# A change to a kernel

A Trainium2 kernel in raw Bass. Each change is traced through the code before it is run; then its result is given, and at the end why.

## The inputs

From the reference program:

~~~python
D_MODEL = 2048
BATCH = 1
SEQ = 512
DEPTH = 1
DEC_BATCH = 8
DEC_SEQ = 4
PAST_LEN = 2048
PAGE_SIZE = 128
EPS = 1e-6
D_RNN = D_MODEL // 2
LRU_BLOCKS = 16
LRU_BLOCK_W = D_RNN // LRU_BLOCKS
CONV_W = 4
LRU_C = 8.0
MLA_HEADS = 16
Q_LORA = D_MODEL // 4
KV_LORA = D_MODEL // 8
NOPE_DIM = 128
ROPE_DIM = 64
V_DIM = 128
ROPE_THETA = 10000.0
Q_BLOCK = 128
MEM_TOKENS = 256
MEM_HEADS = 4
MEM_HEAD_DIM = D_MODEL // 8
N_BRANCH = 3
PEER_HEADS = 8
PEER_KEYS = 128
PEER_EXPERTS = PEER_KEYS * PEER_KEYS
PEER_KEY_DIM = 128
PEER_TOPK = 16
PEER_BLOCK = 128
kernel_name = "hybrid_rglru_mla_mem_peer_step"
~~~

The reference program's inputs, by name, type and shape:

~~~text
x_prompt: float32 [1, 512, 2048]
x_sample: float32 [8, 4, 2048]
cache_mla_ckv: float32 [160, 128, 256]
cache_mla_krope: float32 [160, 128, 64]
cache_mem_k: float32 [8, 256, 4, 256]
cache_mem_v: float32 [8, 256, 4, 256]
state_lru_h: float32 [8, 1024]
state_lru_conv: float32 [8, 3, 1024]
page_table: int32 [8, 16]
mem_prompt: float32 [1, 256, 2048]
g_mix: float32 [2048]
w_in: float32 [2048, 10048]
conv_w: float32 [4, 1024]
conv_b: float32 [1024]
w_rec_a: float32 [16, 64, 64]
b_rec_a: float32 [1024]
w_rec_x: float32 [16, 64, 64]
b_rec_x: float32 [1024]
lru_lambda: float32 [1024]
w_o_lru: float32 [1024, 2048]
g_q_a: float32 [512]
w_q_b: float32 [512, 16, 192]
g_kv_a: float32 [256]
w_kv_b: float32 [256, 16, 256]
w_o_mla: float32 [2048, 2048]
g_mem: float32 [2048]
w_mem_k: float32 [2048, 4, 256]
w_mem_v: float32 [2048, 4, 256]
w_o_mem: float32 [1024, 2048]
w_out: float32 [2048, 2048]
g_ffn: float32 [2048]
w_peer_query: float32 [2048, 8, 2, 128]
peer_sub_keys: float32 [8, 2, 128, 128]
peer_u: float32 [16384, 2048]
peer_v: float32 [16384, 2048]
g_final: float32 [2048]
~~~

## The kernel

This version passes the check below. Parts that the changes do not touch are left out, as marked.

~~~python
from contextlib import ExitStack
import numpy as np
import concourse.bass as bass
from concourse import mybir
F32 = mybir.dt.float32
U32 = mybir.dt.uint32
I32 = mybir.dt.int32
ALU = mybir.AluOpType
ACT = mybir.ActivationFunctionType
AX = mybir.AxisListType
ds = bass.ds
P = 128
D = 2048
SETUP = 16 * 11
KD = D // P
SEQ = 512
NB = 8
NS = 4
SAMP = NB * NS
T = SEQ + SAMP
HALF = T // 2
NRNN = 8
MLA_H = 16
ROPE = 64
PAGES = 16
PAST = PAGES * P
MEM = 256
MEM_H = 4
PH = 8
TOPK = 16
EPS = 1e-6
MLA_SCALE = (128 + 64) ** -0.5
MEM_SCALE = 256 ** -0.5
GELU_A = 0.044715
GELU_S = 0.7978845608028654
SLOT = 2048
NROWS = 4
DENSE = 2
EXPERTS = 128 * 128
TILES = {3: 128, 4: 32, 2: 128, 0: 128, 1: 128}
A_TILES, B_TILES = (3, 4), (0, 1, 2)
A_LO, A_N, B_N = 3 * P, P + SAMP, 3 * P
PAIRS = (3, 4, 2, 0, 1)
JOBS = (("u", 3), ("u", 4), ("v", 3), ("v", 4), ("u", 2), ("v", 2), ("v", 0), ("v", 1))
FINAL = (3, 4, 2, 0, 1)
ELEMS = {2: (0, 128), 0: (128, 256)}
HELD = 72
NBUF = 4
RING = 5
TILE = 2048
GR, QM, QA, CKV, KROPE, XR, NPROJ = 0, 8, 16, 20, 22, 23, 31
HT = 0
PROJ = HT + KD * T
OMLA = PROJ + (NPROJ + 1) * T
RINGAT = OMLA + KD * T
SCR = RINGAT + RING * SLOT
NSCR = 7032
ARENA = SCR + NSCR
MN = OMLA
MEMK = MN + KD * MEM
MEMV = MEMK + 8 * MEM
PROJ_ORDER = [XR + c for c in range(8)] + [GR + c for c in range(8)] + [QA, QA + 1, QA + 2, QA + 3, CKV, CKV + 1, KROPE] + [QM + c for c in range(8)]
def proj_pair(n):
    return n % 3 if n < 16 else (n + 1) % 2
class Count:
    def __init__(self, sem):
        self.sem, self.base, self.k, self.i, self.per = sem, 0, 0, None, 0
    def value(self):
        n = self.base + self.k
        return n if self.i is None else self.i * self.per + n
    def up(self, eng, ins):
        self.k += 1
        ins.then_inc(self.sem, 1)
        eng.wait_ge(self.sem, self.value())
    def enter(self, i, per):
        self.base += self.k
        self.k, self.i, self.per = 0, i, per
    def leave(self, n):
        assert self.k == self.per, (self.sem, self.k, self.per)
        self.base += n * self.per
        self.k, self.i = 0, None
class Stream:
    def __init__(self):
        self.n, self.last, self.landed, self.plan = 0, {}, [0] * RING, {}
# ... lines 85 to 87 left out
        before = [self.landed[s] for s in slots]
# ... lines 89 to 113 left out
PLAN = plan_stream()
STAGES = (("mla_v", 2), ("merge_a", 80), ("out_a", 16), ("query_a", 16), ("merge_b", 80), ("out_b", 16), ("query_b", 16))
FIRST, WEIGHTS = {}, 0
# ... lines 117 to 119 left out
def merge_tile(M):
    if M < 16:
        return FIRST["merge_a"] + 5 * M
    return FIRST["merge_b"] + 5 * (M - 16)
def idx_count(t, r):
    return 4 * PAIRS.index(t) + r // 32 + 1
def build(nc, A, O):
    with ExitStack() as ctx:
        def sb(name, shape, dt=F32):
            return ctx.enter_context(nc.sbuf_tensor(name, shape, dt))
        def sem(name):
            return ctx.enter_context(nc.semaphore(name))
# ... lines 132 to 137 left out
        psum = ctx.enter_context(nc.psum_tensor("psum", [P, 8, 512], F32))
# ... lines 139 to 145 left out
        NVEC = pos
# ... lines 147 to 150 left out
        def v(name, j=0, n=None):
            o, m = at[name]
            return vec[:, o + j:o + j + (n or m - j)]
        def region(off, *shape):
            n = int(np.prod(shape))
            r = arena[:, off:off + n]
            if len(shape) == 2:
                return r.rearrange("p (a b) -> p a b", a=shape[0])
            if len(shape) == 3:
                return r.rearrange("p (a b c) -> p a b c", a=shape[0], b=shape[1])
            return r
        def halves(ap):
            return ap.rearrange("p (a b) -> p a b", a=2)
# ... lines 164 to 177 left out
        W = SEQ + NB * 5
        T1, T2, T3, RA, RU = (region(S0 + 2048 + 576 + n * W, W) for n in range(5))
        LOUT = S0 + 2048 + 576 + 5 * W
# ... lines 181 to 234 left out
        TK = SCR + 2304 + 2 * D
        idx_3, idx_4 = region(TK, P).bitcast(U32), region(TK + P, P).bitcast(U32)
        w_a = region(TK + 2 * P, 2, P)
        idx_s, w_s = region(TK + 4 * P, SAMP).bitcast(U32), region(TK + 4 * P + SAMP, SAMP)
        steps = region(TK + 4 * P + 2 * SAMP, TOPK)
        tsum_a = region(TK + 4 * P + 2 * SAMP + TOPK, 2 * PH)
        assert TK + 4 * P + 2 * SAMP + TOPK + 2 * PH <= SCR + NSCR
        acts_3, atmp_3 = ones[:, :], pages[:, :].bitcast(F32)
        acts_s, atmp_s, gather4 = newmask[:, 0:32], newmask[:, 32:64], newmask[:, 64:96]
        x1_b = region(0, 3, D)
        hf_b = region(PROJ, 3, D)
# ... lines 246 to 251 left out
        BK = PROJ + 3 * D
# ... lines 253 to 262 left out
        def kept_scores(t, u):
            n = 16 * t + u
            return kept[:, n, :] if n < 26 else kept_rest[:, n - 26, :]
        BX = 3 * D
# ... lines 267 to 277 left out
        IDX = {3: idx_3, 4: idx_4, 0: idx_b[:, 0, :], 1: idx_b[:, 1, :], 2: idx_b[:, 2, :]}
        WT = {3: w_a[:, 0, :], 4: w_a[:, 1, :], 0: w_b[:, 0, :], 1: w_b[:, 1, :], 2: w_b[:, 2, :]}
        FIN = {3: lone, 4: x1_s, 0: x1_b[:, 0, :], 1: x1_b[:, 1, :], 2: x1_b[:, 2, :]}
        products = nc.dram_tensor("products", (DENSE * P * EXPERTS, 1), F32, kind="Internal").ap()
        product_cols = products.rearrange("(t p e) o -> p t (e o)", t=DENSE, p=P)
        x1_park = nc.dram_tensor("x1_park", (A_N, D), F32, kind="Internal").ap()
        hf4_park = nc.dram_tensor("hf4_park", (SAMP, D), F32, kind="Internal").ap()
        stage_idx = sb("stage_idx", [P, 16], U32)
        def three(ap):
            return ap.rearrange("p (a n) -> p a n", a=3)
        def four(ap):
            return ap.rearrange("p (a n) -> p a n", a=4)
        def merge_view(M, ap):
            return ap if M < 16 else three(ap)
        def gate(M, j):
            if M < 16:
                return region(SCR + (3 * (M % 2) + j) * A_N, A_N)
            return (proj, hT)[M % 2][:, 3 * j:3 * j + 3, A_LO:SEQ]
        def merge_bank(M, k):
            return psum[:, 2 + 3 * (M % 2) + k, 0:A_N if M < 16 else B_N]
        def gate_bank(M, j):
            return psum[:, (3 * M + j) % 2, 0:A_N if M < 16 else B_N]
        def pair(n):
            return psum[:, 2 * n:2 * n + 2, 0:HALF]
        S = {}
        def s(name):
            if name not in S:
                S[name] = sem(name)
            return S[name]
# ... lines 307 to 310 left out
        def _(sp_):
# ... lines 312 to 314 left out
            def tile(name, j, i, src, n=TILE):
                g = PLAN[name]
                if i is None:
                    eng.wait_ge(ring_used, RING + g["free"][j])
                else:
                    eng.wait_ge(ring_used, i * g["per"] + (RING + g["base"] + j + 1 - g["per"] + g["slack"]))
                eng.dma_start(slots[g["slots"][j]][:, 0:n], src).then_inc(ring_landed[g["slots"][j]], 16)
# ... lines 322 to 335 left out
            def weights(stage, i, src):
                n = FIRST[stage] + i
                if n >= 4:
                    eng.wait_ge(s("w_used"), n - 3)
                eng.dma_start(w_slots[n % 4], src).then_inc(ring_landed[n % 4], 16)
# ... lines 341 to 361 left out
            eng.wait_ge(s("y_stored"), 80)
        first_row, c = {}, 0
        for job in JOBS:
            first_row[job] = c
            c += TILES[job[1]]
        V0 = first_row["v", 2]
        assert V0 % NBUF == 0
        V_ROWS = len(v_rows)
        def place(c):
            if c < V0:
                return rows[c % NBUF], s(f"row_landed{c % NBUF}"), 16 * (c // NBUF + 1)
            r = c - V0
            before = V0 // NBUF if r % V_ROWS < NBUF else 0
            return v_rows[r % V_ROWS], s(f"row_landed{r % V_ROWS}"), 16 * (before + r // V_ROWS + 1)
        @block.gpsimd
        def _(pool):
# ... lines 378 to 395 left out
            for table, t in JOBS:
                if (table, t) == ("u", 4):
                    pool.wait_ge(s("idx_ready"), idx_count(4, 127))
                    for q in range(4):
                        pool.dma_start(idx_s[32 * q:32 * q + 32], idx_4[0:SAMP, 32 * q:32 * q + 32]).then_inc(s("spread"), 16)
                    pool.wait_ge(s("spread"), 128)
                if (table, t) == ("v", 4):
                    pool.wait_ge(s("w_a_ready"), 1)
                    for q in range(4):
                        pool.dma_start(w_s[32 * q:32 * q + 32], w_a[0:SAMP, 1, 32 * q:32 * q + 32]).then_inc(s("spread"), 16)
                n = TILES[t]
                e0, e1 = ELEMS.get(t, (0, 0)) if table == "v" else (0, 0)
                asked = e0
                idx = idx_s if t == 4 else IDX[t]
                for r in range(n):
                    c = first_row[table, t] + r
                    row, landed, _n = place(c)
                    if table == "u" and t != 4 and r % 32 == 0:
# ... lines 414 to 426 left out
                    if (table, t, r) == ("u", 3, 3):
                        pool.wait_ge(s("parked"), 48)
                        for q in range(4):
                            pool.dma_start(lone_s[32 * q:32 * q + 32], hf4_park.rearrange("p (k n) -> p k n", k=KD)).then_inc(s("spread"), 16)
                    if (table, t, r) == ("u", 4, 3):
                        pool.wait_ge(s("rows_used"), first_row["u", 4])
                        pool.dma_start(lone, x1_park[0:P]).then_inc(s("sum3_landed"), 16)
                    if (table, t, r) == ("v", 2, HELD):
# ... lines 435 to 446 left out
        def _(pe):
            mm = nc.tensor.matmul
            def use(name, j, i=None):
                g = PLAN[name]
                n = g["before"][j] + g["step"][j]
                pe.wait_ge(ring_landed[g["slots"][j]], n if i is None else i * g["step"][j] + n)
                return slots[g["slots"][j]]
            def spin(bank, n, width=512):
                for _ in range(n):
                    mm(psum[:, bank, 512 - width:512], ones[:, :], hT[:, 0, 0:width], start=True, stop=True)
            def cols(out, w, rhs, start, stop):
                for a in range(2):
                    last = mm(out[:, a, :], w, rhs[:, a * HALF:(a + 1) * HALF], start=start, stop=stop)
                return last
            def square_sums(name, nk, out, sq, width):
                for k in range(nk):
                    pe.wait_ge(s(name + "_squared"), k + 1)
                    for a, o in enumerate(out):
                        last = mm(o, ones[:, :], sq(k)[:, a * width:(a + 1) * width], start=(k == 0), stop=(k == nk - 1))
                    last.then_inc(s(name + "_summed"), 1)
# ... lines 467 to 470 left out
            def project(n):
                w = use(f"proj{n}", 0)
                if n >= 3:
                    stored = n - 2 if n < 17 else n - 1
                    pe.wait_ge(s("proj_stored"), stored + RING)
                for k in range(KD):
                    last = cols(pair(proj_pair(n)), w[:, k * P:(k + 1) * P], hT[:, k, :], k == 0, k == KD - 1)
                last.then_inc(ring_used, 1)
            def mem_sums(lo, hi):
                for k in range(lo, hi):
                    pe.wait_ge(s("mem_squared"), k + 1)
                    mm(psum[:, 6, 0:MEM], ones[:, :], mem_sq[k % 8], start=(k == 0), stop=(k == KD - 1)).then_inc(s("mem_summed"), 1)
            def lru_gates(c):
                pe.wait_ge(s("conv_done"), c + 1)
                if c >= 1:
                    pe.wait_ge(s("gate_tanh"), 2 * c)
                cols(pair(2), bd[:, c, :], proj[:, XR + c, :], True, True)
                cols(pair(3), bd[:, 8 + c, :], proj[:, XR + c, :], True, True).then_inc(s("gates_ready"), 1)
# ... lines 489 to 659 left out
            def turn_out(b):
                pe.wait_ge(s("smla_scaled"), b + 1)
                for c in range(2):
                    last = nc.tensor.transpose(psum[:, 7, 256 + 64 * c:320 + 64 * c], ob[:, c * P:(c + 1) * P], ident[0:64, 0:64])
                last.then_inc(s("smla_out_turned"), 1)
# ... lines 665 to 682 left out
                def weigh_pages(g):
                    pe.wait_ge(s("smla_pT"), 5 * b + g + 1)
                    if g == 0 and b >= 1:
                        pe.wait_ge(s("smla_stored"), b)
                    for j in range(4):
                        pg = 4 * g + j
                        last = mm(psum[0:64, 7, 0:256], spT[:, pg, :], page_buf[:, pg, 384:640], start=(pg == 0), stop=False)
                    last.then_inc(s("past_used"), 1)
# ... lines 691 to 706 left out
            def weight(n):
                pe.wait_ge(ring_landed[n % 4], PLAN["end"]["landed"][n % 4] + 16 * (n // 4 + 1))
                return w_slots[n % 4]
# ... lines 710 to 719 left out
            def merge(M):
                lo, hi = (A_LO, T) if M < 16 else (0, A_LO)
                first = merge_tile(M)
                def prod(w, off, src, k0, n, out, signal):
                    for k in range(n):
                        last = mm(out, w[:, (off + k) * P:(off + k + 1) * P], src[:, k0 + k, lo:hi], start=(k == 0), stop=(k == n - 1))
                    last.then_inc(signal, 1)
                w = weight(first)
                if M >= 1:
                    pe.wait_ge(s("gate_done"), 3 * M - 1)
                prod(w, 0, hT, 0, KD, gate_bank(M, 0), s("w_used"))
                w = weight(first + 1)
                if M >= 1:
                    pe.wait_ge(s("gate_done"), 3 * M)
                prod(w, 0, hT, 0, KD, gate_bank(M, 1), s("w_used"))
                w = weight(first + 2)
                if M >= 2:
                    pe.wait_ge(s("merge_step"), 5 * (M - 1))
                if M == 17:
                    pe.wait_ge(s("qT_stored"), 16)
                if M == 16:
                    pe.wait_ge(s("ranked"), 16)
                    pe.wait_ge(s("scores_kept"), 16)
                prod(w, 0, proj, GR, 8, merge_bank(M, 0), s("lru_ready"))
                prod(w, 8, proj, QM, 8, merge_bank(M, 1), s("w_used"))
                w = weight(first + 3)
                pe.wait_ge(s("gate_done"), 3 * M + 1)
                prod(w, 0, hT, 0, KD, gate_bank(M, 2), s("w_used"))
                w = weight(first + 4)
                prod(w, 0, omla, 0, KD, merge_bank(M, 2), s("w_used"))
            for M in range(16):
                merge(M)
            pe.wait_ge(s("merge_step"), 80)
            for n in range(4):
                for q in range(4):
                    w = weight(FIRST["out_a"] + 4 * n + q).rearrange("p (k n) -> p k n", k=4)
                    for ti, t in enumerate(A_TILES):
                        r = TILES[t]
                        if q == 0 and n >= 2:
                            pe.wait_ge(s("x1_stored"), 2 * (n - 2) + ti + 1)
                        for k in range(4):
                            last = mm(psum[0:r, 4 + 2 * (n % 2) + ti, :], merged_a[:, 4 * q + k, ti * P:ti * P + r], w[:, k, :],
                                      start=(q == 0 and k == 0), stop=(q == 3 and k == 3))
                    last.then_inc(s("w_used"), 1)
            for ti, (t, hf) in enumerate(((3, lone), (4, hf_4))):
                r = TILES[t]
                pe.wait_ge(s("hf_done"), ti + 1)
                for g in range(4):
                    u = 4 * ti + g
                    if u >= 2:
                        pe.wait_ge(s("hfT_stored"), u - 1)
                    for j in range(4):
                        last = nc.tensor.transpose(psum[:, 5 + u % 2, j * P:j * P + r], hf[0:r, (4 * g + j) * P:(4 * g + j + 1) * P], ident[0:r, 0:r])
                    last.then_inc(s("hf_turned"), 1)
            pe.wait_ge(s("hfT_stored"), 8)
            pe.wait_ge(s("keys_landed"), 16)
            for u in range(17):
                if u < 16:
                    w = weight(FIRST["query_a"] + u)
                    if u >= 2:
                        pe.wait_ge(s("qT_stored"), u - 1)
                    for k in range(KD):
                        last = mm(psum[:, 5 + u % 2, 0:A_N], w[:, k * P:(k + 1) * P], hfT_a[:, k, :], start=(k == 0), stop=(k == KD - 1))
                    last.then_inc(s("w_used"), 1)
                if u >= 1:
                    q = u - 1
                    pe.wait_ge(s("qT_stored"), q + 1)
                    if q >= 2:
                        pe.wait_ge(s("ranked"), q - 1)
                        pe.wait_ge(s("scores_kept"), q - 1)
                    for ti, t in enumerate(A_TILES):
                        r = TILES[t]
                        last = mm(psum[0:r, ((7, 2), (3, 4))[ti][q % 2], 0:P], qT_a[:, q % 2, ti * P:ti * P + r], keysT_a[:, q, :], start=True, stop=True)
                    last.then_inc(s("scored"), 1)
            for M in range(16, 32):
                merge(M)
            pe.wait_ge(s("merge_step"), 160)
            for n in range(4):
                for q in range(4):
                    w = weight(FIRST["out_b"] + 4 * n + q).rearrange("p (k n) -> p k n", k=4)
                    for t in B_TILES:
                        if q == 0 and n >= 2:
                            pe.wait_ge(s("x1_stored"), 8 + 3 * (n - 2) + t + 1)
                        for k in range(4):
                            last = mm(psum[:, 3 * (n % 2) + t, :], merged_b[:, 4 * q + k, t * P:(t + 1) * P], w[:, k, :],
                                      start=(q == 0 and k == 0), stop=(q == 3 and k == 3))
                    last.then_inc(s("w_used"), 1)
            pe.wait_ge(s("x1_stored"), 8 + 12)
            for t in B_TILES:
                pe.wait_ge(s("hf_done"), 2 + t + 1)
                for g in range(4):
                    u = 4 * t + g
                    if u >= 4:
                        pe.wait_ge(s("hfT_stored"), 8 + u - 3)
                    for j in range(4):
                        last = nc.tensor.transpose(psum[:, u % 4, j * P:(j + 1) * P], hf_b[:, t, (4 * g + j) * P:(4 * g + j + 1) * P], ident)
                    last.then_inc(s("hf_turned"), 1)
            pe.wait_ge(s("hfT_stored"), 8 + 12)
            pe.wait_ge(s("keys_landed"), 32)
            for u in range(17):
                if u < 16:
                    w = weight(FIRST["query_b"] + u)
                    if u >= 2:
                        pe.wait_ge(s("qT_stored"), 16 + u - 1)
                    for k in range(KD):
                        last = mm(psum[:, u % 2, 0:B_N], w[:, k * P:(k + 1) * P], hfT_b[:, k, :], start=(k == 0), stop=(k == KD - 1))
                    last.then_inc(s("w_used"), 1)
                if u >= 1:
                    q = u - 1
                    pe.wait_ge(s("qT_stored"), 16 + q + 1)
                    if q >= 2:
                        pe.wait_ge(s("ranked"), 16 + q - 1)
                        pe.wait_ge(s("scores_kept"), 16 + 2 * (q - 1))
                    for t in B_TILES:
                        last = mm(psum[:, (4 if t < 2 else 2) + q % 2, t * P:(t + 1) * P], qT_b[:, q % 2, t * P:(t + 1) * P], keysT_b[:, q, :], start=True, stop=True)
                    last.then_inc(s("scored"), 1)
            U_LANDED = [PLAN["end"]["landed"][j] + 16 * len(range(j, WEIGHTS, 4)) for j in range(4)]
            for n in range(256):
                b, k0 = n // 8, 2 * (n % 8)
                pe.wait_ge(ring_landed[n % 4], U_LANDED[n % 4] + 16 * (n // 4 + 1))
                for t in range(DENSE):
# ... lines 841 to 854 left out
        def _(act):
# ... lines 856 to 868 left out
            def squares(name, nk, src, width, landed=None):
                for k in range(nk):
                    if landed:
                        landed(k)
                    if k >= 2:
                        act.wait_ge(s(name + "_summed"), k - 1)
                    a_((T1, T2)[k % 2][:, 0:width], src(k), ACT.Square).then_inc(s(name + "_squared"), 1)
            def root(name, r):
                act.wait_ge(s(name + "_inv"), 1)
                a_(r, r, ACT.Sqrt).then_inc(s(name + "_rms"), 1)
# ... lines 879 to 885 left out
            def mem_squares(lo, hi):
                for k in range(lo, hi):
                    if k >= 8:
                        act.wait_ge(s("mem_summed"), k - 7)
                    a_(mem_sq[k % 8], mn[:, k, :], ACT.Square).then_inc(s("mem_squared"), 1)
            def conv_input(c):
                act.wait_ge(s("proj_stored"), c + 1 + RING)
                if c >= 1:
                    act.wait_ge(s("conv_done"), c)
                else:
                    act.wait_ge(s("xp_zeroed"), 1)
                a_(xp[:, 3:], proj[:, XR + c, 0:SEQ], ACT.Copy).then_inc(s("xp_copied"), 1)
# ... lines 898 to 957 left out
            def exp(out, in_, bias, scale, total, signal):
                return a_(out, in_, ACT.Exp, bias=bias, scale=scale, accum_out=total).then_inc(signal, 1)
# ... lines 960 to 1030 left out
            def gates(M):
                for j, after in enumerate((1, 2, 4)):
                    act.wait_ge(s("w_used"), merge_tile(M) + after)
                    if j == 0 and M >= 2:
                        act.wait_ge(s("merge_step"), 5 * (M - 1))
                    a_(gate(M, j), merge_view(M, gate_bank(M, j)), ACT.Tanh, scale=0.5).then_inc(s("gate_done"), 1)
            def square(name, t, out, src):
                a_(out, src, ACT.Square, accum_out=v("e", t, 1)[0:TILES[t]]).then_inc(s(name + "_squared"), 1)
            def norm_root(name, t, turn):
                act.wait_ge(s(name + "_inv"), turn + 1)
                r = v("s", t, 1)[0:TILES[t]]
                a_(r, r, ACT.Sqrt).then_inc(s(name + "_rms"), 1)
            for M in range(16):
                gates(M)
            act.wait_ge(s("w_used"), FIRST["out_a"])
            act.dma_start(keysT_a, A["keysT"]).then_inc(s("keys_landed"), 16)
            act.wait_ge(s("x1_stored"), 7)
            square("ffn", 3, lone, x1_3)
            act.wait_ge(s("x1_stored"), 8)
            square("ffn", 4, hf_4[0:SAMP], x1_4[0:SAMP])
            norm_root("ffn", 3, 0)
            norm_root("ffn", 4, 1)
            act.dma_start(x1_park[0:P], x1_3).then_inc(s("parked"), 16)
            act.dma_start(x1_park[P:A_N], x1_4[0:SAMP]).then_inc(s("parked"), 16)
            act.wait_ge(s("hf_done"), 2)
            act.dma_start(hf4_park, hf_4[0:SAMP]).then_inc(s("parked"), 16)
            for u in range(8):
                g, lo, r = u % 4, (u // 4) * P, (P, SAMP)[u // 4]
                act.wait_ge(s("hf_turned"), u + 1)
                a_(hfT_a[:, 4 * g:4 * g + 4, lo:lo + r], four(psum[:, 5 + u % 2, :])[:, :, 0:r], ACT.Copy).then_inc(s("hfT_stored"), 1)
            act.wait_ge(s("parked"), 48)
            for u in range(17):
                if u < 16:
                    act.wait_ge(s("w_used"), FIRST["query_a"] + u + 1)
                    if u >= 2:
                        act.wait_ge(s("scored"), u - 1)
                    a_(qT_a[:, u % 2, :], psum[:, 5 + u % 2, 0:A_N], ACT.Copy).then_inc(s("qT_stored"), 1)
                if u >= 1:
                    act.wait_ge(s("scored"), u)
                    a_(scores_s[0:SAMP, u - 1, :], psum[0:SAMP, (3, 4)[(u - 1) % 2], 0:P], ACT.Copy).then_inc(s("scores_kept"), 1)
            def gelu_tanh(turn, x):
                act.wait_ge(s("gelu_in"), turn + 1)
                a_(x, x, ACT.Tanh, scale=GELU_S).then_inc(s("gelu_tanh"), 1)
            for M in range(16, 32):
                gates(M)
                if M == 24:
                    act.wait_ge(s("top_shifted"), 1)
                    a_(w_a, w_a, ACT.Exp).then_inc(s("top_exp"), 1)
                if M == 25:
                    gelu_tanh(0, atmp_3)
                if M == 28:
                    gelu_tanh(1, atmp_s)
            act.wait_ge(s("w_used"), FIRST["out_b"])
            act.wait_ge(s("merge_step"), 160)
            for t in B_TILES:
                act.dma_start(x1_b[:, t, :], A["x_tok"][t * P:(t + 1) * P, :]).then_inc(s("x_tok_landed"), 16)
            act.dma_start(gain_b, A["g_ffn"].broadcast_to([P, D])).then_inc(s("gain_landed"), 16)
            act.dma_start(keysT_b, A["keysT"]).then_inc(s("keys_landed"), 16)
            for t in B_TILES:
                act.wait_ge(s("x1_stored"), 8 + 10 + t)
                square("ffn", t, hf_b[:, t, :], x1_b[:, t, :])
            for t in B_TILES:
                norm_root("ffn", t, 2 + t)
            for u in range(12):
                t, g = u // 4, u % 4
                act.wait_ge(s("hf_turned"), 8 + u + 1)
                a_(hfT_b[:, 4 * g:4 * g + 4, t * P:(t + 1) * P], four(psum[:, u % 4, :]), ACT.Copy).then_inc(s("hfT_stored"), 1)
            act.dma_start(x1_s[0:SAMP], x1_park[P:A_N]).then_inc(s("x_tok_landed"), 16)
            for u in range(17):
                if u < 16:
                    act.wait_ge(s("w_used"), FIRST["query_b"] + u + 1)
                    if u >= 2:
                        act.wait_ge(s("scored"), 16 + u - 1)
                    a_(qT_b[:, u % 2, :], psum[:, u % 2, 0:B_N], ACT.Copy).then_inc(s("qT_stored"), 1)
                if u >= 1:
                    act.wait_ge(s("scored"), 16 + u)
                    for t in range(2):
                        a_(kept_scores(t, u - 1), psum[:, 4 + (u - 1) % 2, t * P:(t + 1) * P], ACT.Copy).then_inc(s("scores_kept"), 1)
            act.dma_start(gain_f, A["g_final"].broadcast_to([P, D])).then_inc(s("gain_landed"), 16)
            for b in range(32):
                g = b % 2
                act.wait_ge(s("w_used"), WEIGHTS + 8 * b + 8)
                if b >= 2:
                    act.wait_ge(s(f"products_stored{g}"), 16 * (b // 2))
                for t in range(DENSE):
                    a_(product_buf[:, g, t, :], psum[:, 4 + DENSE * g + t, :], ACT.Copy).then_inc(s("products_copied"), 1)
                act.wait_ge(s("products_copied"), DENSE * (b + 1))
                act.dma_start(product_cols[:, :, 512 * b:512 * b + 512], product_buf[:, g]).then_inc(s(f"products_stored{g}"), 16)
                if b == 17:
                    act.wait_ge(s("top_shifted"), 2)
                    a_(w_b, w_b, ACT.Exp).then_inc(s("top_exp"), 1)
                if b == 21:
# ... lines 1123 to 1136 left out
        def _(dve):
            V = nc.vector
            own = Count(s("dve_step"))
            def do(ins):
                own.up(dve, ins)
# ... lines 1142 to 1147 left out
            def norm(name, sums, r, nk, nf, x, gain):
                dve.wait_ge(s(name + "_summed"), nk)
                do(V.tensor_scalar(r, sums, 1.0 / nf, EPS, ALU.mult, ALU.add))
                V.reciprocal(r, r).then_inc(s(name + "_inv"), 1)
                dve.wait_ge(s(name + "_rms"), 1)
                for k in range(nk):
                    V.scalar_tensor_tensor(x(k), x(k), v(gain, k, 1), r, ALU.mult, ALU.mult).then_inc(s(name + "_normed"), 1)
# ... lines 1155 to 1167 left out
            def keep_proj(n):
                dve.wait_ge(ring_used, n + 1 + RING)
                V.tensor_tensor(halves(proj[:, PROJ_ORDER[n], :]), pair(proj_pair(n)), halves(x_scale), ALU.mult).then_inc(s("proj_stored"), 1)
# ... lines 1171 to 1262 left out
            def neg_max(scores, nm, scale, signal):
                do(V.tensor_reduce(nm, scores, AX.X, ALU.max, negate=True))
                V.tensor_scalar(nm, nm, scale, None, ALU.mult).then_inc(signal, 1)
            def normalise(p, rc, total, signal):
                do(V.reciprocal(rc, total))
                V.tensor_scalar(p, p, rc, None, ALU.mult).then_inc(signal, 1)
# ... lines 1269 to 1290 left out
            PER = 2 * (1 + 16)
# ... lines 1292 to 1326 left out
            def queries(b):
                q = qs2[b % 2]
                for c in range(2):
                    do(V.tensor_copy(q[:, c, :], qabs[:, c, b, :]))
                V.tensor_copy(q[0:ROPE, 2, :], qpe[:, b, :]).then_inc(s("qs_ready"), 1)
            def keep_out(b):
                dve.wait_ge(s("smla_out_turned"), b + 1)
                o = os_.rearrange("p c (h b q) -> p c h b q", h=MLA_H, b=NB)
                do(V.tensor_copy(o[:, 0, :, b, :], psum[:, 7, 256:320].rearrange("p (h q) -> p h q", h=MLA_H)))
                V.tensor_copy(o[:, 1, :, b, :], psum[:, 7, 320:384].rearrange("p (h q) -> p h q", h=MLA_H)).then_inc(s("smla_stored"), 1)
            queries(0)
            for b in range(NB):
# ... lines 1339 to 1341 left out
                for half in range(2):
                    dve.wait_ge(s("past_scored"), 3 * b + 2 + half)
                    do(V.tensor_reduce(v("nm", 2 * half, 1)[0:64], psum[0:64, 2 * half:2 * half + 2, :], AX.XY, ALU.max, negate=True))
                do(V.tensor_tensor(v("nm", 0, 1)[0:64], v("nm", 0, 1)[0:64], v("nm", 2, 1)[0:64], ALU.min))
                V.tensor_scalar(v("nm", 0, 1)[0:64], v("nm", 0, 1)[0:64], v("nm", 1, 1)[0:64], MLA_SCALE, ALU.min, ALU.mult).then_inc(s("smla_max"), 1)
                if b + 1 < NB:
                    queries(b + 1)
# ... lines 1349 to 1357 left out
            V.tensor_copy(omla[:, :, SEQ:T], psum[:, 0, :].rearrange("p (h t) -> p h t", h=MLA_H)).then_inc(s("omla_done"), 1)
            ms = s("merge_step")
            def products_in(M):
                g0, g1 = gate(M, 0), gate(M, 1)
                dve.wait_ge(s("gate_done"), 3 * M + 1)
                dve.wait_ge(s("lru_ready"), M + 1)
                V.scalar_tensor_tensor(g0, g0, 1.0, merge_view(M, merge_bank(M, 0)), ALU.add, ALU.mult).then_inc(ms, 1)
                dve.wait_ge(s("gate_done"), 3 * M + 2)
                dve.wait_ge(s("w_used"), merge_tile(M) + 3)
                V.scalar_tensor_tensor(g1, g1, 1.0, merge_view(M, merge_bank(M, 1)), ALU.add, ALU.mult).then_inc(ms, 1)
                dve.wait_ge(ms, 5 * M + 2)
                V.tensor_tensor(g0, g0, g1, ALU.add).then_inc(ms, 1)
            def merge_out(M):
                g0, g2 = gate(M, 0), gate(M, 2)
                out = merged_a[:, M, :] if M < 16 else three(merged_b[:, M - 16, :])
                dve.wait_ge(s("gate_done"), 3 * M + 3)
                dve.wait_ge(s("w_used"), merge_tile(M) + 5)
                V.scalar_tensor_tensor(g2, g2, 1.0, merge_view(M, merge_bank(M, 2)), ALU.add, ALU.mult).then_inc(ms, 1)
                dve.wait_ge(ms, 5 * M + 4)
                V.tensor_tensor(out, g0, g2, ALU.add).then_inc(ms, 1)
# ... lines 1378 to 1386 left out
            def norm_scale(name, t, turn):
                r = v("s", t, 1)[0:TILES[t]]
                dve.wait_ge(s(name + "_squared"), turn + 1)
                do(V.tensor_scalar(r, v("e", t, 1)[0:TILES[t]], 1.0 / D, EPS, ALU.mult, ALU.add))
                V.reciprocal(r, r).then_inc(s(name + "_inv"), 1)
            def norm_rows(name, t, turn, out, src, gain, signal):
                n = TILES[t]
                dve.wait_ge(s(name + "_rms"), turn + 1)
                V.scalar_tensor_tensor(out, src, v("s", t, 1)[0:n], gain, ALU.mult, ALU.mult).then_inc(s(signal), 1)
# ... lines 1396 to 1401 left out
            def best16(scores, top, where, spare):
                dve.sem_inc(s("turn"), 1)
                do(V.max(top[:, 0:8], scores))
                dve.sem_inc(s("turn"), 1)
                do(V.max_index(where[:, 0:8], top[:, 0:8], scores))
                dve.sem_inc(s("turn"), 1)
                do(V.match_replace(spare, top[:, 0:8], scores, low))
                dve.sem_inc(s("turn"), 1)
                do(V.max(top[:, 8:16], spare))
                dve.sem_inc(s("turn"), 1)
                do(V.max_index(where[:, 8:16], top[:, 8:16], spare))
# ... lines 1413 to 1419 left out
            def rank_samples(lo, hi):
                for u in range(lo, hi):
                    dve.wait_ge(s("scores_kept"), u + 1)
                    best16(scores_s[0:SAMP, u, :], v16_a[0:SAMP, u, 16:32], is_a[0:SAMP, 1, :], sc2_s[0:SAMP])
                    do(V.tensor_copy(i16_a[0:SAMP, u, 16:32], is_a[0:SAMP, 1, :]))
# ... lines 1425 to 1451 left out
            def pairs_a(t, h0):
                ti = A_TILES.index(t)
                pairs(t, h0, v16_a[:, :, 16 * ti:16 * ti + 16], i16_a[:, :, 16 * ti:16 * ti + 16], cand_a, eq_a, small_a)
            def pairs_b(t, h0):
                pairs(t, h0, v16_b[:, t], i16_b[:, t], cand_b, eq_b, small_b)
            def shift_tops(w, tsum):
                wv = w.rearrange("p t (h k) -> p (t h) k", k=TOPK)
                do(V.tensor_copy(tsum, wv[:, :, 0:1].squeeze(2)))
                V.tensor_tensor(wv, wv, tsum.unsqueeze(2).broadcast_to([P, tsum.shape[1], TOPK]), ALU.subtract).then_inc(s("top_shifted"), 1)
            def share_tops(w, tsum, turn, signal):
                wv = w.rearrange("p t (h k) -> p (t h) k", k=TOPK)
                dve.wait_ge(s("top_exp"), turn + 1)
                do(V.tensor_reduce(tsum, wv, AX.X, ALU.add))
                do(V.reciprocal(tsum, tsum))
                V.tensor_tensor(wv, wv, tsum.unsqueeze(2).broadcast_to([P, tsum.shape[1], TOPK]), ALU.mult).then_inc(signal, 1)
            def gelu_in(x, src):
                do(V.scalar_tensor_tensor(x, src, GELU_A, src, ALU.mult, ALU.mult))
                V.scalar_tensor_tensor(x, x, 1.0, src, ALU.add, ALU.mult).then_inc(s("gelu_in"), 1)
            def gelu_out(turn, x, src, w):
                dve.wait_ge(s("gelu_tanh"), turn + 1)
                do(V.scalar_tensor_tensor(x, x, 1.0, src, ALU.add, ALU.mult))
                do(V.scalar_tensor_tensor(x, x, 0.5, w, ALU.mult, ALU.mult))
            def u_row(c, h, out):
                row, landed, n = place(c)
                dve.wait_ge(landed, n)
                V.tensor_tensor_reduce(row, row, h, 1.0, 0.0, ALU.mult, ALU.add, out).then_inc(s("rows_used"), 1)
            taken = 0
            def take(n):
                nonlocal taken
                for c in range(taken, taken + n):
                    if c < first_row["u", 4]:
                        u_row(c, lone, acts_3[:, c:c + 1])
                    elif c < first_row["v", 3]:
                        r = c - first_row["u", 4]
                        row, landed, k = place(c)
                        dve.wait_ge(s("spread"), 64)
                        dve.wait_ge(landed, k)
                        row = row.rearrange("p (k n) -> p k n", k=KD)
                        V.tensor_tensor_reduce(row, row, lone_s, 1.0, 0.0, ALU.mult, ALU.add, acts_s[:, r:r + 1]).then_inc(s("rows_used"), 1)
                    elif c >= first_row["v", 4]:
                        r = c - first_row["v", 4]
                        row, landed, k = place(c)
                        dve.wait_ge(landed, k)
                        w = atmp_s[:, r:r + 1]
                        if r == 0:
                            dve.sem_inc(s("x1_done"), 1)
                            ins = V.tensor_scalar(acc_s, row, w, None, ALU.mult)
                        else:
                            ins = V.scalar_tensor_tensor(acc_s, row, w, acc_s, ALU.mult, ALU.add)
                        ins.then_inc(s("rows_used"), 1)
                        dve.wait_ge(s("rows_used"), c + 1)
                    else:
                        r = c - first_row["v", 3]
                        if r == 0:
                            dve.wait_ge(s("sum3_landed"), 16)
                        row, landed, k = place(c)
                        dve.wait_ge(landed, k)
                        V.scalar_tensor_tensor(lone, row, atmp_3[:, r:r + 1], lone, ALU.mult, ALU.add).then_inc(s("rows_used"), 1)
                        dve.wait_ge(s("rows_used"), c + 1)
                taken += n
            dve.wait_ge(s("parked"), 48)
            pairs_a(3, 0)
            pairs_a(3, 2)
            take(4)
            pairs_a(3, 4)
            take(4)
            pairs_a(3, 6)
            take(4)
            products_in(16)
            merge_out(16)
            rank_samples(0, 6)
            take(5)
            products_in(17)
            take(10)
            for M in range(18, 32):
                if M == 25:
                    share_tops(w_a, tsum_a, 0, s("w_a_ready"))
                    dve.wait_ge(s("rows_used"), first_row["u", 4])
                    gelu_in(atmp_3, acts_3)
                if M == 26:
                    dve.wait_ge(s("w_a_ready"), 1)
                    gelu_out(0, atmp_3, acts_3, WT[3])
                if M == 27:
                    dve.wait_ge(s("rows_used"), first_row["v", 3])
                    gelu_in(atmp_s, acts_s)
                take(4)
                merge_out(M - 1)
                if M in (18, 19):
                    rank_samples(5 * M - 84, 5 * M - 79)
                if 20 <= M < 24:
                    pairs_a(4, 2 * (M - 20))
                if M == 23:
                    shift_tops(w_a, tsum_a)
                take(7)
                products_in(M)
                if M < 31:
                    take(4)
            merge_out(31)
            take(4)
            dve.wait_ge(s("x_tok_landed"), 32 + 48)
            for n in range(4):
                dve.wait_ge(s("w_used"), FIRST["out_b"] + 4 * n + 4)
                for t in B_TILES:
                    x = x1_b[:, t, n * 512:(n + 1) * 512]
                    V.scalar_tensor_tensor(x, psum[:, 3 * (n % 2) + t, :], 0.5, x, ALU.mult, ALU.add).then_inc(s("x1_stored"), 1)
                if n < 3:
                    take(16)
            for t in B_TILES:
                norm_scale("ffn", t, 2 + t)
            dve.wait_ge(s("gain_landed"), 32)
            for t in B_TILES:
                norm_rows("ffn", t, 2 + t, hf_b[:, t, :], x1_b[:, t, :], gain_b, "hf_done")
            dve.wait_ge(s("hf_done"), 5)
            take(3)
            dve.wait_ge(s("spread"), 64 + 64 + 64)
            gelu_out(1, atmp_s, acts_s, w_s)
            dve.wait_ge(s("hfT_stored"), 8 + 12)
            def rank_b(t, u, scores):
                best16(scores, v16_b[:, t, u, :], is_b[:, t, :], sc2_b)
                return V.tensor_copy(i16_b[:, t, u, :], is_b[:, t, :])
            for u in range(16):
                dve.wait_ge(s("scored"), 16 + u + 1)
                rank_b(2, u, psum[:, 2 + u % 2, 2 * P:3 * P]).then_inc(s("ranked"), 1)
                dve.wait_ge(s("ranked"), 16 + u + 1)
                take(2)
            assert taken == first_row["u", 2]
            dve.sem_inc(s("x1_done"), 1)
            pairs_b(2, 0)
            dve.wait_ge(s("qT_stored"), 16 + 16)
            do(V.tensor_copy(acc[0], four(hf_b[:, 2, :])))
            dve.wait_ge(s("scores_kept"), 16 + 32)
            for r in range(P):
                row, landed, n = place(first_row["u", 2] + r)
                dve.wait_ge(landed, n)
                V.tensor_tensor_reduce(four(row), four(row), acc[0], 1.0, 0.0, ALU.mult, ALU.add, acts_2[:, r:r + 1]).then_inc(s("rows_used"), 1)
                if r in (3, 7, 11):
                    pairs_b(2, (r + 1) // 2)
                if 12 <= r < 52 and r % 5 == 0:
                    for n in range(4 * (r // 5 - 3), 4 * (r // 5 - 3) + 4):
                        do(rank_b(n // 16, n % 16, kept_scores(n // 16, n % 16)))
                if 52 <= r < 92 and r % 5 == 0:
                    pairs_b((r // 5 - 11) // 4, 2 * ((r // 5 - 11) % 4))
                if r == 92:
                    shift_tops(w_b, tsum_b)
            dve.wait_ge(s("rows_used"), V0)
            gelu_in(atmp_b[:, 2, :], acts_2)
            share_tops(w_b, tsum_b, 1, s("w_b_ready"))
            dve.wait_ge(s("w_b_ready"), 1)
            gelu_out(2, atmp_b[:, 2, :], acts_2, WT[2])
            dve.wait_ge(s("gain_landed"), 48)
            for job, t in enumerate((2, 0, 1)):
                a = acc[job % 2]
                if t < DENSE:
                    x, src = atmp_b[:, t, :], dense_acts[:, t * P:(t + 1) * P]
                    dve.wait_ge(s(f"elems_landed{t}"), 16 * 128)
                    gelu_in(x, src)
                    gelu_out(3 + t, x, src, WT[t])
                for r in range(P):
                    c = first_row["v", t] + r
                    row, landed, n = place(c)
                    dve.wait_ge(landed, n)
                    V.scalar_tensor_tensor(a, four(row), atmp_b[:, t, r:r + 1], a if r else four(x1_b[:, t, :]), ALU.mult, ALU.add).then_inc(s("rows_used"), 1)
                    dve.wait_ge(s("rows_used"), c + 1)
                    if job == 0:
                        if r == 84:
                            norm_scale("fin", 3, 0)
# ... lines 1618 to 1637 left out
def layouts(np, inp):
    f = {k: np.asarray(a) for k, a in inp.items()}
    def blocks(w):
        k, n = w.shape[0] // P, w.shape[1] // P
        return np.ascontiguousarray(w.reshape(k, P, n, P).transpose(2, 1, 0, 3).reshape(n, P, k * P))
    def feat(x):
        return np.ascontiguousarray(x.T.reshape(-1, P, x.shape[0]).transpose(1, 0, 2))
# ... lines 1645 to 1648 left out
    A = {"x_cols": feat(x_tok)}
    A["w_proj"] = blocks(np.concatenate([gr, qm, qa, ckv, kr, kr, xr], 1))
    A["w_mem_k"] = blocks(f["w_mem_k"].reshape(D, 1024))
    def moving(w, n):
        return np.ascontiguousarray(w.reshape(4, 4, P, n, 512).transpose(3, 0, 2, 1, 4).reshape(4 * n, P, 2048))
# ... lines 1654 to 1692 left out
    def col(a):
        return a.reshape(-1, P).T
# ... lines 1695 to 1707 left out
    where = np.concatenate([np.arange(SEQ), PAST + np.tile(np.arange(NS), NB)]).astype(np.float32)
# ... lines 1709 to 1713 left out
    A["steps"] = np.tile(np.arange(TOPK, dtype=np.float32), (P, 1))
    return A
N_POOL = 160
OUTS = {"y_tok": (T, D), "ckv": (P, 2, T), "krope": (ROPE, T), "memk": (P, 8, MEM), "memv": (P, 2, 1024),
        "h_last": (P, 8, NB + 1), "conv_last": (P, 8, (NB + 1) * 3)}
def kernel(**inputs):
# ... lines 1720 to 1723 left out
    A = {k: nc.dram_tensor("in_" + k, a.shape, mybir.dt.from_np(a.dtype), kind="ExternalInput").ap() for k, a in arrays.items()}
    O = {k: nc.dram_tensor("out_" + k, shape, F32, kind="ExternalOutput").ap() for k, shape in OUTS.items()}
# ... lines 1726 to 1728 left out
    def tok(a):
        return np.ascontiguousarray(a.transpose(2, 1, 0).reshape(a.shape[2], -1))
# ... lines 1731 to 1738 left out
~~~

## The check

Each version is built for the chip and then run in the instruction-level simulator with its race detector on. The run must end, and the outputs must be finite and agree with the reference within bounds. A version can fail by a data race, a semaphore race, a deadlock, NaN or inf, wrong values, a read of memory that it has not written, or a refusal by the build. The simulator fills memory that was never written with NaN and refuses most reads of bytes that still belong to an earlier tile.

## Change 1, to the kernel above

~~~diff
--- before.py
+++ after.py
@@ -793,9 +793,11 @@
                     last.then_inc(s("scored"), 1)
             for M in range(16, 32):
                 merge(M)
-            pe.wait_ge(s("merge_step"), 160)
+            pe.wait_ge(s("gate_done"), 96)
             for n in range(4):
                 for q in range(4):
+                    if n == 0:
+                        pe.wait_ge(s("merge_step"), 160 if q == 3 else 153)
                     w = weight(FIRST["out_b"] + 4 * n + q).rearrange("p (k n) -> p k n", k=4)
                     for t in B_TILES:
                         if q == 0 and n >= 2:
@@ -1076,9 +1078,9 @@
                 if M == 24:
                     act.wait_ge(s("top_shifted"), 1)
                     a_(w_a, w_a, ACT.Exp).then_inc(s("top_exp"), 1)
-                if M == 25:
+                if M == 26:
                     gelu_tanh(0, atmp_3)
-                if M == 28:
+                if M == 29:
                     gelu_tanh(1, atmp_s)
             act.wait_ge(s("w_used"), FIRST["out_b"])
             act.wait_ge(s("merge_step"), 160)
@@ -1526,12 +1528,13 @@
             for M in range(18, 32):
                 if M == 25:
                     share_tops(w_a, tsum_a, 0, s("w_a_ready"))
+                if M == 26:
                     dve.wait_ge(s("rows_used"), first_row["u", 4])
                     gelu_in(atmp_3, acts_3)
-                if M == 26:
+                if M == 27:
                     dve.wait_ge(s("w_a_ready"), 1)
                     gelu_out(0, atmp_3, acts_3, WT[3])
-                if M == 27:
+                if M == 28:
                     dve.wait_ge(s("rows_used"), first_row["v", 3])
                     gelu_in(atmp_s, acts_s)
                 take(4)
@@ -1542,7 +1545,7 @@
                     pairs_a(4, 2 * (M - 20))
                 if M == 23:
                     shift_tops(w_a, tsum_a)
-                take(7)
+                take(4 if M == 31 else 6)
                 products_in(M)
                 if M < 31:
                     take(4)
@@ -1555,14 +1558,14 @@
                     x = x1_b[:, t, n * 512:(n + 1) * 512]
                     V.scalar_tensor_tensor(x, psum[:, 3 * (n % 2) + t, :], 0.5, x, ALU.mult, ALU.add).then_inc(s("x1_stored"), 1)
                 if n < 3:
-                    take(16)
+                    take((15, 15, 8)[n])
             for t in B_TILES:
                 norm_scale("ffn", t, 2 + t)
             dve.wait_ge(s("gain_landed"), 32)
             for t in B_TILES:
                 norm_rows("ffn", t, 2 + t, hf_b[:, t, :], x1_b[:, t, :], gain_b, "hf_done")
             dve.wait_ge(s("hf_done"), 5)
-            take(3)
+            take(5)
             dve.wait_ge(s("spread"), 64 + 64 + 64)
             gelu_out(1, atmp_s, acts_s, w_s)
             dve.wait_ge(s("hfT_stored"), 8 + 12)
@@ -1573,7 +1576,7 @@
                 dve.wait_ge(s("scored"), 16 + u + 1)
                 rank_b(2, u, psum[:, 2 + u % 2, 2 * P:3 * P]).then_inc(s("ranked"), 1)
                 dve.wait_ge(s("ranked"), 16 + u + 1)
-                take(2)
+                take(min(4 if u % 2 else 3, first_row["u", 2] - taken))
             assert taken == first_row["u", 2]
             dve.sem_inc(s("x1_done"), 1)
             pairs_b(2, 0)
~~~

### Trace

1. The diff, in order.
 - PE, before out_b: the wait `merge_step` 160 becomes `gate_done` 96, plus waits of 153 (q 0 to 2) or 160 (q 3) inside n = 0. This touches PSUM banks 0-2 and `merged_b`.
 - ACT: `gelu_tanh(0, atmp_3)` moves from M 25 to 26, and `gelu_tanh(1, atmp_s)` from M 28 to 29.
 - DVE: `gelu_in(atmp_3)` moves from M 25 to 26, `gelu_out(0)` from 26 to 27, `gelu_in(atmp_s)` from 27 to 28.
 - DVE: `take(7)` becomes 6, or 4 at M 31.
 - DVE: `take(16)` three times becomes 15, 15, 8; `take(3)` becomes `take(5)`.
 - DVE: `take(2)` in the rank loop becomes `take(min(4 if u % 2 else 3, ...))`.

2. Row numbers. JOBS with TILES give first rows: u3 0, u4 128, v3 160, v4 288, u2 320, v2 448.

3. PE early start: are banks 0-2 free at `gate_done` 96 and `merge_step` 153? `gate_bank` uses banks 0 and 1; 96 = 3 × 32 means ACT's last gate read is complete. Bank 2 is `merge_bank(30, 0)`, since 2 + 3 × 0 + 0 = 2. DVE counts five steps per merge, in the order `merge_out(M-1)`, `products_in(M)`. After `merge_out(29)` the count from the start is 150; `products_in(30)` brings 151, 152, 153. The third step waits for `5 * M + 2` = 152, so 153 covers the read of bank 2. `merge_bank(31, k)` is 5, 6, 7, and banks 3 and 4 of M 30 are untouched by n = 0.

4. Are the `merged_b` columns written? q 0, 1, 2 read indices 0-11, that is M 16-27, complete at 140, below 153. q 3 reads 12-15, M 28-31, and waits 160. n = 1 uses banks 3, 4, 5 and comes after the 160. Closed by `160 if q == 3 else 153`.

5. Can these PE waits hang? `gate_done` 96 needs ACT's gates(31), fed by `w_used` increments PE has already issued, and by `merge_step` 150. `merge_step` 153 and 160 need DVE, whose steps need `w_used` and `lru_ready` from merges already issued, plus rows. No out_b result feeds them. ACT's `x_tok` loads still wait for 160.

6. DVE take counts. Before the loop: 4 + 4 + 4 + 5 + 10 = 27. Passing code: 13 × 15 + 11 = 206 gives 233, +4 = 237, +48 = 285, +3 = 288, then 16 × 2 gives 320. New code: 13 × 14 + 8 = 190 gives 217, +4 = 221, +38 = 259, +5 = 264, then eight pairs of 3 + 4 = 56 gives 320. The assertion `taken == first_row["u", 2]` holds.

7. Are the waits on `rows_used` met by rows already taken? At the start of M the count is 27 + 14(M − 18). At M 26 it is 139, at least 128, so `gelu_in(atmp_3, acts_3)` has all 128 sums. At M 25 it would have been 125, which explains the move. At M 27 it is 153, below 160, so `gelu_out(0)` precedes the first v3 row, taken later in M 27. At M 28 it is 167, at least 160, so `acts_s` is complete for `gelu_in(atmp_s)`.

8. ACT pairing. `gelu_tanh(0)` after gates(26) waits `gelu_in` 1, made by DVE at the start of M 26, after `products_in(25)`, which needs `gate_done` 77 only. `gelu_out(0)` at M 27 waits `gelu_tanh` 1; ACT needs gates(26), whose PE merge needs `merge_step` 125, reached at M 25's `merge_out(24)`. `gelu_tanh(1)` after gates(29) waits `gelu_in` 2, made at M 28; gates(29) needs 140, made by `merge_out(27)` in M 28. No cycle among these three engines.

9. After `take(5)` DVE runs `dve.wait_ge(s("spread"), 64 + 64 + 64)`. Who brings `spread` to 192? Pool makes 64 with `lone_s` at ("u", 3, 3), 64 with `idx_s` at the head of ("u", 4), and 64 with `w_s` at the head of ("v", 4). The printed lines give no other increments. The last group stands before the v4 row loop, so Pool's instruction stream must first pass all rows of job v3, up to row 287.

10. Can Pool issue row 287 while DVE has consumed only 264 rows? `place` puts c < V0 = 448 in `rows[c % NBUF]`, NBUF 4. Row 287 goes to rows[3], as do rows 283, 279, 275, 271, 267. The lines in Pool's loop that hold each row back (414-426) are left out. Yet the buffer's reader is DVE, and u rows are even written in place by it, so a gather into rows[c % 4] must follow use of row c − 4. Without such a hold the passing kernel, whose takes come far apart, would overwrite unread rows and could not satisfy the race detector.

11. With that hold, the run by hand: DVE finishes `take(5)` with rows 259-263, giving `rows_used` 264. Pool can issue rows up to 267, whose predecessor 263 is used. Row 268 goes into rows[0] and needs row 264 used, a count of 265. DVE will take row 264 only in the rank loop at u = 0, which stands after the wait for `spread` 192. DVE's stream is in program order, so nothing later there can run.

12. Does anything else break the circle? `rows_used` is raised only by DVE takes up to this point; the printed ACT, PE and sync lines do not raise it. Could the count hang on fewer than 192? The wait names 64 + 64 + 64, and only 128 have been made. In the passing code 288 rows were consumed before this wait, so Pool had room for row 287 and reached the `w_s` DMAs; the wait then closed. Here 24 v3 rows, 264-287, have moved behind it. Pool needs `rows_used` at 284 to get past row 287.

13. Correctness of the moved rows otherwise: the v3 rows accumulate into `lone`, read again at `norm_scale("fin", 3, 0)` much later, and each waits for `rows_used` c + 1. v4 rows begin at 288 inside the rank loop, after `gelu_out(1)`. These would be in order if reached.

14. Weighing. The PE start, the gelu moves and the totals all close. Pool waits at row 268 for DVE's row 264, and DVE waits for the `w_s` spread that Pool issues only after row 287. This circle is met on every schedule. The only unseen element is the literal Pool hold, which the four-buffer reuse requires. The forecast is a deadlock at the `spread` 192 wait.

Verdict before the run: it deadlocks (chance of passing: 4 in 100).

### Result

The version deadlocked.

~~~text
DeadlockException: Deadlock detected!
simulate(): machine quiescent with 7 timeline(s) still parked — deadlock:
  Core 0: PL waits for DVE, DVE waits for PL.
  The program has branches, so an instruction said to be still to come may never run.
  Core 0: PL is stuck at I-2659 (EventSemaphore, just before kernel.py:424): rows_used (Sem131) is 264 and must be >= 265. DVE I-19652 (TensorScalarPtr, kernel.py:1511) would add 1, but comes 16 instructions after I-19627, where DVE is stuck; 567 more instructions would add to it.
  Core 0: DVE is stuck at I-19627 (EventSemaphore, just before kernel.py:1474): spread (Sem130) is 128 and must be >= 192. PL I-2759 (DMACopy, kernel.py:405) would add 16, but comes 60 instructions after I-2659, where PL is stuck; 3 more instructions would add to it.
  Core 0: ACT is stuck at I-15493 (Activation, kernel.py:1110): scored (Sem211) is 18 and must be >= 19. PE I-12845 (Matmult, kernel.py:836) would add 1, but comes 3 instructions after I-12842, where PE is stuck; 13 more instructions would add to it.
  Core 0: SP is stuck at I-661 (DMACopy, kernel.py:340): w_used (Sem111) is 214 and must be >= 215. PE I-12863 (Matmult, kernel.py:827) would add 1, but comes 20 instructions after I-12842, where PE is stuck; 267 more instructions would add to it.
  Core 0: PE is stuck at I-12842 (EventSemaphore, just before kernel.py:836): ranked (Sem212) is 16 and must be >= 17. DVE I-19649 (TensorCopy, kernel.py:1574) would add 1, but comes 14 instructions after I-19627, where DVE is stuck; 15 more instructions would add to it.
~~~

## Trying a fix

Steps 9 to 12 found this fault. PL's line has `rows_used` at 264 against 265; DVE's has `spread` at 128 against 192. Twenty-four v3 rows stand behind the wait that needs them. Moving wait and `gelu_out(1, ...)` to row 288, the first reader of its weights, keeps the new split.

~~~diff
--- before.py
+++ after.py
@@ -1567,6 +1567,4 @@
             dve.wait_ge(s("hf_done"), 5)
             take(5)
-            dve.wait_ge(s("spread"), 64 + 64 + 64)
-            gelu_out(1, atmp_s, acts_s, w_s)
             dve.wait_ge(s("hfT_stored"), 8 + 12)
             def rank_b(t, u, scores):
@@ -1577,4 +1575,7 @@
                 rank_b(2, u, psum[:, 2 + u % 2, 2 * P:3 * P]).then_inc(s("ranked"), 1)
                 dve.wait_ge(s("ranked"), 16 + u + 1)
+                if taken == first_row["v", 4]:
+                    dve.wait_ge(s("spread"), 64 + 64 + 64)
+                    gelu_out(1, atmp_s, acts_s, w_s)
                 take(min(4 if u % 2 else 3, first_row["u", 2] - taken))
             assert taken == first_row["u", 2]
~~~

The rank loop brings 264 to exactly 288 after u = 6, so the condition holds once, at u = 7, before the first v4 row. Pool can by then pass row 287 and issue the `w_s` DMAs. The risk is storage: `w_s`, `acts_s` and `atmp_3` must survive some ranking steps, and the placement of the ranking scratch is left out. The live `idx_s` and `steps` beside `w_s` make a clash there unlikely; `atmp_3` is less certain. Chance of passing: 82 in 100.

The patched version passed the check.

The pass confirms that the cycle was the only failure the check met in this version; the patched version was not run on a chip. It cures the fault and keeps the new row split. It gives up `gelu_out(1, ...)` before the rank loop. "Twenty-four v3 rows stand behind the wait that needs them": 24 stand there, but the wait needs 20 of them used. `take(25)` in place of `take(5)` before the wait would supply those; this was not run.

## Why change 1 failed

A buffer ring lets its producer run only its depth ahead of the rows used, so a consumer may wait on a later producer instruction only once it has freed enough rows. Before the change all 288 rows up to the v4 job were consumed first. The rule comes from code and message. A chip would hang too (not run): the Trainium skill's debugging page on hangs lists unsatisfiable semaphore waits as a cause.

The trace in hindsight. The forecast was right. Steps 9 to 12 decided it, and they hold. One detail of step 13 is false, though nothing in the verdict rests on it: `norm_scale("fin", 3, 0)` does not read `lone`; its printed lines wait for `fin_squared` and read `v("e", t, 1)`. Step 10 rested on left-out lines for Pool's hold; it inferred the hold from the four-buffer reuse, and the message settles it. The early PE start, the moved `gelu_in`, `gelu_tanh` and `gelu_out(0)` calls and the take totals, closed in steps 3 to 8, remain unchanged in the patched version, which passed.

To carry over. When consumption of a buffer ring is rebalanced across a wait, count the rows used before that wait, add the ring depth, and check that the producer's stream can reach the instruction that meets it.
